# A change to a kernel

A Trainium2 kernel in Tile for eight cores. Each change is traced through the code before it is run; then its result is given, and at the end why.

## The inputs

From the reference program:

~~~python
D_MODEL = 1024
BATCH = 1
SEQ = 512
DEPTH = 2
N_META = 16
N_EVEN = (DEPTH + 1) // 2
N_ODD = DEPTH // 2
S5_WIDTH = D_MODEL // 2
S5_GROUP = 16
S5_GROUPS = S5_WIDTH // S5_GROUP
S5_STATE = 64
S5_DT_MIN = 0.001
S5_DT_MAX = 0.1
SB_HEAD_DIM = 64
SB_WIDTH = D_MODEL // 2
SB_HEADS = SB_WIDTH // SB_HEAD_DIM
SB_BLOCK = 128
HG_WIDTH = D_MODEL
HG_DK = 128
HG_HEADS = HG_WIDTH // HG_DK
HG_DV = HG_WIDTH // HG_HEADS
HG_CHUNK = 64
D_FF = 4 * D_MODEL
IN_AB = S5_WIDTH + 3 * SB_WIDTH
IN_C = 4 * HG_WIDTH
ALPHA = (2.0 * DEPTH) ** 0.25
BETA = (8.0 * DEPTH) ** -0.25
LN_EPS = 1e-5
RMS_EPS = 1e-6
kernel_name = 'hybrid_s5_stickbreak_hgrn2_deepnorm_meta'
~~~

The reference program's inputs, by name, type and shape, before any split over the cores:

~~~text
x: bfloat16 [1, 512, 1024]
meta: bfloat16 [16, 1024]
w_in_ab: bfloat16 [1, 1024, 2048]
s5_lam_re: bfloat16 [1, 32, 64]
s5_lam_im: bfloat16 [1, 32, 64]
s5_log_dt: bfloat16 [1, 32]
s5_b_re: bfloat16 [1, 32, 64, 16]
s5_b_im: bfloat16 [1, 32, 64, 16]
s5_c_re: bfloat16 [1, 32, 16, 64]
s5_c_im: bfloat16 [1, 32, 16, 64]
s5_d: bfloat16 [1, 32, 16]
s5_w_glu: bfloat16 [1, 512, 512]
s5_b_glu: bfloat16 [1, 512]
w_out_ab: bfloat16 [1, 1024, 1024]
w_in_c: bfloat16 [1, 1024, 4096]
hgrn_gamma: bfloat16 [2, 1024]
hgrn_norm_g: bfloat16 [1, 1024]
w_out_c: bfloat16 [1, 1024, 1024]
ln_mix_g: bfloat16 [2, 1024]
ln_mix_b: bfloat16 [2, 1024]
mlp_w_up: bfloat16 [2, 1024, 4096]
mlp_b_up: bfloat16 [2, 4096]
mlp_w_down: bfloat16 [2, 4096, 1024]
mlp_b_down: bfloat16 [2, 1024]
ln_mlp_g: bfloat16 [2, 1024]
ln_mlp_b: bfloat16 [2, 1024]
~~~

## The kernel

This version passes the check below. Parts that the changes do not touch are left out, as marked.

~~~python
import math
from concourse import mybir
import concourse.bass as bass
F32 = mybir.dt.float32
BF = mybir.dt.bfloat16
AF = mybir.ActivationFunctionType
ALU = mybir.AluOpType
A8 = ("core_a", "core_b", "hbm")
GROUPS = [list(range(8))]
ALPHA = (2.0 * 2) ** 0.25
TWO_PI = 2.0 * math.pi
MAGIC = 1.5 * 2.0 ** 23
def input_shard_spec():
    return {
        "x": (None, A8, None),
        "meta": (A8, None),
        "s5_lam_re": (None, A8, None),
        "s5_lam_im": (None, A8, None),
        "s5_log_dt": (None, A8),
        "s5_b_re": (None, A8, None, None),
        "s5_b_im": (None, A8, None, None),
        "s5_c_re": (None, A8, None, None),
# ... lines 23 to 30 left out
def kernel(tc, ins, outs):
    nc = tc.nc
    V, S, P, T = nc.vector, nc.scalar, nc.gpsimd, nc.tensor
    out = outs[0]
    ctx = []
    def enter(cm):
        ctx.append(cm)
        return cm.__enter__()
    sb = enter(tc.sbuf_pool(name="sb", bufs=1))
    pp = enter(tc.psum_pool(name="pp", bufs=8))
    def t(name, shape, dt=F32, tag=None, bufs=1):
        if tag:
            return sb.tile(shape, dt, name=name, tag=tag, bufs=bufs)
        return sb.tile(shape, dt, name=name)
    def ps(shape, dt=F32):
        return pp.tile(shape, dt, name="ps", tag="ps")
    def bc(ap, shape, axis):
        return ap.unsqueeze(axis).to_broadcast(shape)
    NT = (34, 32)
# ... lines 50 to 56 left out
    mR = [t(f"mR{a}", [128, 8, 32], BF) for a in range(2)]
    fin = [hB[a][:, 0:2048].rearrange("p (r f) -> p r f", r=8) for a in range(2)]
    def hview(tile_, nt):
        return tile_[:, 0:64 * nt].rearrange("p (r k j) -> p r k j", r=8, k=8)
    cc = enter(tc.collective(
        replica_groups=GROUPS, sems=18,
        shared_outs=[x[:] for x in [hT0, yR, oR] + hA + hB + rcv + mR]))
    sems = list(cc.sems)
    def gather(dst, src, pat="R p f -> S p R f"):
        sem = sems.pop()
        inc = cc.remote_dma_broadcast_einops(dst, src, remote_sem=sem, repeat=pat)
        cc.wait_inc(sem, inc, acquire=[dst])
    def exchange(dst, src, pat="R p S f -> S p R f"):
        sem = sems.pop()
        inc = cc.remote_dma_broadcast_einops(dst, src, remote_sem=sem, rearrange=pat)
        cc.wait_inc(sem, inc, acquire=[dst])
# ... lines 73 to 75 left out
    S.dma_start(out=x_own[64:66, :], in_=ins["meta"][:, :])
# ... lines 77 to 80 left out
    def load_ab(n, i):
        return nc.sync.dma_start(out=wab[:, :, n], in_=wab_in[:, :, i, bass.ds(pid * 64, 64)])
# ... lines 83 to 85 left out
    S.dma_start(out=prow[0:4, 0:64], in_=ins["s5_lam_re"][0])
    S.dma_start(out=prow[4:8, 0:64], in_=ins["s5_lam_im"][0])
    ldt = t("ldt", [128, 4], BF)
    S.dma_start(out=ldt[:], in_=ins["s5_log_dt"][0:1, :].to_broadcast([128, 4]))
# ... lines 90 to 104 left out
    def queued(d):
        if len(loads) >= 2:
            tc.add_manual_dep(d.ins, loads[-2].ins.name, sync_dep, reason="bounded weight queue")
        loads.append(d)
    def load_rows(dst, src, n, step):
        for k in range(0, n, step):
            queued(nc.sync.dma_start(out=dst[:, k:k + step], in_=src.rearrange("(k p) f -> p k f", p=128)[:, k:k + step]))
    ones = t("ones", [128, 128], BF)
    V.memset(ones[:], 1.0)
    ident = t("ident", [128, 128], BF)
    P.affine_select(out=ident[:], in_=ones[:], pattern=[[-1, 128]], compare_op=ALU.is_equal,
                    fill=0.0, base=0, channel_multiplier=1)
    NJ = 17
# ... lines 118 to 124 left out
    onesd = t("onesd", [128, 128], BF)
# ... lines 126 to 129 left out
    P.affine_select(out=negL[:], in_=negones[:], pattern=[[-1, 128]], compare_op=ALU.is_ge,
                    fill=0.0, base=0, channel_multiplier=1)
# ... lines 132 to 134 left out
    P.affine_select(out=negm[:], in_=zer[:], pattern=[[1, 128]], compare_op=ALU.is_gt,
                    fill=-1e30, base=0, channel_multiplier=-1)
    causal = t("causal", [128, 128], BF)
    P.affine_select(out=causal[:], in_=ones[:], pattern=[[1, 128]], compare_op=ALU.is_ge,
                    fill=0.0, base=0, channel_multiplier=-1)
    eps_ln = t("eps_ln", [128, 1])
# ... lines 141 to 157 left out
        V.tensor_scalar(out=hb0[0][:, 4 * kh:4 * kh + 4, 32:34], in0=p0[:, :, 64:66], scalar1=ALPHA, scalar2=None,
                        op0=ALU.mult)
    warm = t("warm", [128, 512], BF)
    V.memset(warm[:], 0.0)
    def keep_warm(n, cols=512):
        w_ps = ps([128, cols])
        for _ in range(n):
            w_last = T.matmul(w_ps[:], lhsT=ident[:], rhs=warm[:, 0:cols], start=True, stop=True)
        return w_last
# ... lines 167 to 184 left out
    P2 = t("P2", [128, 4, 66], BF)
    P.memset(P1[:, :, 0:1], 0.0)
    P.memset(P2[:, :, 0:1], 0.0)
    G = t("G", [128, 4, 15, 16], BF)
# ... lines 189 to 192 left out
        P.tensor_scalar(out=hb0[a][:, :, 0:32].rearrange("p (h k) j -> p h k j", h=2),
                        in0=hv[:, :, bass.ds(pb, 1), 0:128].rearrange("p h b (k j) -> p h (b k) j", j=32),
                        scalar1=ALPHA, scalar2=None, op0=ALU.mult)
# ... lines 196 to 198 left out
    row = {}
# ... lines 200 to 202 left out
        row[nm] = at
# ... lines 204 to 209 left out
    at += 2
    nc.sync.dma_start(out=vrow[at:at + 1, :], in_=ins["hgrn_norm_g"][:, :])
    row["norm_g"] = at
    at += 1
    NV = at
    bglu = t("bglu", [1, 512], BF)
    nc.sync.dma_start(out=bglu[:], in_=ins["s5_b_glu"][:, :])
    brow = t("brow", [1, 1024], BF)
    nc.sync.dma_start(out=brow[:], in_=ins["ln_mlp_b"][1:2, :])
    load_rows(wup[0], ins["mlp_w_up"][0], 8, 4)
    load_rows(wdn[0], ins["mlp_w_down"][0], 4, 1)
    wc_in = ins["w_in_c"][0].rearrange("(k p) (t c) -> p k t c", p=128, t=4)
    for i in (1, 3, 2, 0):
        for k in (0, 4):
            queued(nc.sync.dma_start(out=wc[:, k:k + 4, i], in_=wc_in[:, k:k + 4, i, bass.ds(pid * 128, 128)]))
    load_rows(wup[1], ins["mlp_w_up"][1], 8, 2)
    load_rows(wdn[1], ins["mlp_w_down"][1], 4, 1)
# ... lines 227 to 234 left out
    S.activation(out=dt[:], in_=ldt[:], func=AF.Exp)
    ea = t("ea", [128, NJ, 4])
    av = t("av", [128, 4])
    V.tensor_tensor(out=av[:], in0=lre, in1=dt[:], op=ALU.mult)
    qv = t("qv", [128, 4])
    V.tensor_tensor(out=qv[:], in0=lim, in1=dt[:], op=ALU.mult)
    V.tensor_scalar(out=qv[:], in0=qv[:], scalar1=1.0 / TWO_PI, scalar2=None, op0=ALU.mult)
    sh = [128, NJ, 4]
    V.tensor_tensor(out=ea[:], in0=bc(jj[:], sh, 2), in1=bc(av[:], sh, 1), op=ALU.mult)
    S.activation(out=ea[:], in_=ea[:], func=AF.Exp)
    th = t("th", [128, 4])
    S.activation(out=th[:], in_=av[:], func=AF.Tanh, scale=0.5)
# ... lines 247 to 249 left out
    def frac(dst, src, shape, nm):
        rnd = t("rnd_" + nm, shape, tag="X2", bufs=5)
        V.tensor_scalar(out=rnd[:], in0=src, scalar1=MAGIC, scalar2=MAGIC, op0=ALU.add, op1=ALU.subtract)
        return V.tensor_tensor(out=dst, in0=src, in1=rnd[:], op=ALU.subtract)
    tr = t("tr", [128, 35, 4])
    V.tensor_tensor(out=tr[:, 0:NJ], in0=bc(jj[:], sh, 2), in1=bc(qv[:], sh, 1), op=ALU.mult)
    V.tensor_scalar(out=tr[:, NJ:2 * NJ], in0=tr[:, 0:NJ], scalar1=0.25, scalar2=None, op0=ALU.add)
    V.tensor_scalar(out=tr[:, 34], in0=qv[:], scalar1=0.5, scalar2=None, op0=ALU.mult)
    frac(tr[:], tr[:], [128, 35, 4], "j")
    sc_ = t("sc_", [128, 35, 4])
    S.activation(out=sc_[:], in_=tr[:], func=AF.Sin, scale=TWO_PI)
    rt = t("rt", [128, 2, 4, 66], tag="X2", bufs=5)
    V.tensor_tensor(out=rt[:, 0], in0=bc(tr[:, 8], [128, 4, 66], 2), in1=bc(cidx[:], [128, 4, 66], 1), op=ALU.mult)
    V.tensor_scalar(out=rt[:, 1], in0=rt[:, 0], scalar1=0.25, scalar2=None, op0=ALU.add)
# ... lines 264 to 266 left out
    sinT, cosT = rot[:, 0], rot[:, 1]
    def vt(nm, a, b, op):
        o = t(nm, [128, 4])
        V.tensor_tensor(out=o[:], in0=a, in1=b, op=op)
        return o[:]
    omt = t("omt", [128, 4])
    V.tensor_scalar(out=omt[:], in0=th[:], scalar1=-0.5, scalar2=0.5, op0=ALU.mult, op1=ALU.add)
# ... lines 274 to 279 left out
    V.scalar_tensor_tensor(out=nre[:], in0=n2, scalar=-2.0, in1=n1, op0=ALU.mult, op1=ALU.add)
# ... lines 281 to 294 left out
    cim_op = V.tensor_tensor(out=cim_t[:], in0=a6, in1=inv[:], op=ALU.mult)
    cim = cim_t[:]
    pc = t("pc", [128, NJ, 4])
    V.tensor_tensor(out=pc[:], in0=ea[:], in1=sc_[:, NJ:2 * NJ], op=ALU.mult)
# ... lines 299 to 301 left out
    def xin(k):
        return hv[:, k // 4, :, 32 * (k % 4):32 * (k % 4) + 32]
    def min_(k):
        return hv[:, k // 4, :, 128 + k % 4]
    uT = t("uT", [64, 528], BF, tag="X1", bufs=16)
    qT = t("qT", [64, 528], BF, tag="X1", bufs=16)
    kT = t("kT", [64, 528], BF, tag="X1", bufs=16)
    vT = t("vT", [128, 528], BF, tag="X1", bufs=16)
    m_ps = [ps([128, 16]) for _ in range(2)]
    k_acts = []
    def project(p):
        for hf in range(2):
            j_ps = ps([128, 256])
            for k in range(8):
                last = T.matmul(j_ps[:], lhsT=wab[:, k, 2 * p:2 * p + 2, :], rhs=xin(k)[:, 8 * hf:8 * hf + 8],
                                start=(k == 0), stop=(k == 7))
            cs = slice(16 + 256 * hf, 272 + 256 * hf)
            if p == 0:
                with tc.issue_after(rot_act.ins):
                    S.activation(out=qT[:, cs], in_=j_ps[0:64, :], func=AF.Copy, scale=0.125)
                    k_acts.append(S.copy(kT[:, cs], j_ps[64:128, :]))
            else:
                with tc.issue_after(cim_op.ins):
                    V.tensor_copy(uT[:, cs], j_ps[0:64, :])
                    if hf == 0:
                        V.tensor_copy(vT[64:128, cs], j_ps[64:128, :])
                    else:
                        with tc.issue_after(k_acts[-1].ins):
                            S.copy(vT[64:128, cs], j_ps[64:128, :])
        for k in range(8):
            last = T.matmul(m_ps[p][:], lhsT=wab[:, k, 2 * p:2 * p + 2, :], rhs=min_(k), start=(k == 0), stop=(k == 7))
        if p == 0:
          with tc.issue_after(cim_op.ins):
            V.tensor_scalar(out=qT[:, 0:16], in0=m_ps[0][0:64, :], scalar1=0.125, scalar2=None, op0=ALU.mult)
            V.tensor_copy(kT[:, 0:16], m_ps[0][64:128, :])
        else:
            V.tensor_copy(uT[:, 0:16], m_ps[1][0:64, :])
            V.tensor_copy(vT[64:128, 0:16], m_ps[1][64:128, :])
        return last
    qk_last = project(0)
    with tc.issue_after(k_acts[-1].ins):
        S.preload_act_table_set("softplus")
    with tc.issue_after(rt_op.ins):
        cr2 = t("cr2", [64, 2, 128], BF)
        V.tensor_copy(cr2[:, 0, 0:64], crow[:, 0:64])
        V.tensor_scalar(out=cr2[:, 0, 64:128], in0=crow[:, 64:128], scalar1=-1.0, scalar2=None, op0=ALU.mult)
        V.tensor_scalar(out=cr2[:, 1, 0:64], in0=crow[:, 64:128], scalar1=-1.0, scalar2=None, op0=ALU.mult)
        V.tensor_scalar(out=cr2[:, 1, 64:128], in0=crow[:, 0:64], scalar1=-1.0, scalar2=None, op0=ALU.mult)
        c_ps = ps([128, 2, 64], BF)
        with tc.issue_after(qk_last.ins):
            for i in range(2):
                T.transpose(c_ps[:, i, :], cr2[:, i, :], ident[0:64, 0:64])
        cst = t("cst", [128, 2, 4, 16], BF)
        V.tensor_copy(cst[:], c_ps[:].rearrange("p i (g c) -> p i g c", g=4))
        cf = t("cf", [128, 2, 4, 16])
        V.tensor_copy(cf[:], c_ps[:].rearrange("p i (g c) -> p i g c", g=4))
        drep = t("drep", [4, 8, 16], BF)
        V.tensor_copy(drep[:], drow[:].unsqueeze(1).to_broadcast([4, 8, 16]))
        d_ps = ps([128, 4], BF)
        with tc.issue_after(qk_last.ins):
            cd_last = T.transpose(d_ps[:], drep[:], ident[0:4, 0:4])
        dcol = t("dcol", [128, 4])
        V.tensor_copy(dcol[:], d_ps[:])
        bsw = t("bsw", [128, 4, 16])
        V.tensor_scalar(out=bsw[0:64], in0=bst[64:128], scalar1=-1.0, scalar2=None, op0=ALU.mult)
        V.tensor_copy(bsw[64:128], bst[0:64])
    with tc.issue_after(cd_last.ins):
        uv_last = project(1)
    sh3 = [128, 4, 16]
    bbs = t("bbs", sh3)
    bbw = t("bbw", sh3)
    tmp = t("tmpb", sh3)
    V.tensor_tensor(out=bbs[:], in0=bst[:], in1=bc(cre, sh3, 2), op=ALU.mult)
    V.tensor_tensor(out=tmp[:], in0=bsw[:], in1=bc(cim, sh3, 2), op=ALU.mult)
    V.tensor_tensor(out=bbs[:], in0=bbs[:], in1=tmp[:], op=ALU.add)
    V.tensor_tensor(out=bbw[:], in0=bsw[:], in1=bc(cre, sh3, 2), op=ALU.mult)
    tmp2 = t("tmpb2", sh3)
    V.tensor_tensor(out=tmp2[:], in0=bst[:], in1=bc(cim, sh3, 2), op=ALU.mult)
    V.tensor_tensor(out=bbw[:], in0=bbw[:], in1=tmp2[:], op=ALU.subtract)
    zb = [ps([128, 512]) for _ in range(4)]
    zreg = {0: zb[0][:, 0:512], 1: zb[1][:, 0:384], 3: zb[1][:, 384:512], 2: zb[2][:, 0:256],
            "mm": zb[2][0:16, 256:272], "mx": zb[3][0:16, 0:512]}
    def score(kt):
        T.matmul(zreg[kt], lhsT=kT[:, 16 + 128 * kt:144 + 128 * kt], rhs=qT[:, 16 + 128 * kt:528], start=(kt != 3), stop=False,
                 skip_group_check=True)
        T.matmul(zreg[kt][:, 0:128], lhsT=ident[:], rhs=negm[:], start=False, stop=True, skip_group_check=True)
    with tc.issue_after(uv_last.ins):
# ... lines 389 to 401 left out
    def banks(fn):
        fn(wt[1][:], sp[1][:], zb[1][:])
        fn(wreg[2], spreg[2], zreg[2])
        fn(wt[0][:], sp[0][:], zb[0][:])
        fn(wreg["mx"], spreg["mx"], zreg["mx"])
        fn(wreg["mm"], spreg["mm"], zreg["mm"])
# ... lines 408 to 412 left out
    def per_group(ap):
        return ap.unsqueeze(2).to_broadcast(big)
    def per_power(ap):
        return ap.rearrange("p j g -> p g j").unsqueeze(3).to_broadcast(big)
    ga = t("ga", big, tag="X2", bufs=5)
    gb = t("gb", big, tag="X2", bufs=5)
    V.tensor_tensor(out=ga[:], in0=per_group(bbs[:]), in1=per_power(pc[:, 9:17]), op=ALU.mult)
    V.tensor_tensor(out=gb[:], in0=per_group(bbw[:]), in1=per_power(psn[:, 9:17]), op=ALU.mult)
    V.tensor_tensor(out=G[:, :, 0:8, :], in0=ga[:], in1=gb[:], op=ALU.add)
    F1 = t("F1", [128, 4, 8, 16], BF, tag="X1", bufs=16)
    F2 = t("F2", [128, 4, 8, 16], BF, tag="X1", bufs=16)
    fa = [t(f"fa{i}", big, tag="X2", bufs=5) for i in range(4)]
    P.tensor_tensor(out=fa[0][:], in0=per_group(cf[:, 0]), in1=per_power(pc[:, 1:9]), op=ALU.mult)
    P.tensor_tensor(out=fa[1][:], in0=per_group(cf[:, 1]), in1=per_power(psn[:, 1:9]), op=ALU.mult)
    P.tensor_tensor(out=F1[:], in0=fa[0][:], in1=fa[1][:], op=ALU.add)
    P.tensor_tensor(out=fa[2][:], in0=per_group(cf[:, 1]), in1=per_power(pc[:, 1:9]), op=ALU.mult)
    P.tensor_tensor(out=fa[3][:], in0=per_group(cf[:, 0]), in1=per_power(psn[:, 1:9]), op=ALU.mult)
    P.tensor_tensor(out=F2[:], in0=fa[2][:], in1=fa[3][:], op=ALU.subtract)
# ... lines 431 to 445 left out
    V.tensor_scalar(out=xb[:, :, 1, 64:128], in0=g_ps[:, :, 0:64], scalar1=-1.0, scalar2=None, op0=ALU.mult)
# ... lines 447 to 455 left out
    t_ps = ps([128, 4, 8, 16])
# ... lines 457 to 468 left out
    V.tensor_tensor(out=r1[:], in0=X_ps[:], in1=cosT, op=ALU.mult)
    V.tensor_tensor(out=r2[:], in0=Xs_ps[:], in1=sinT, op=ALU.mult)
    V.tensor_tensor(out=r1[:], in0=r1[:], in1=r2[:], op=ALU.add)
    W = t("W", [128, 4, 66], tag="X1", bufs=16)
    V.tensor_tensor_scan(out=W[:].rearrange("p g c -> p (g c)"), data0=r8[:].rearrange("p g c -> p (g c)"),
                         data1=r1[:].rearrange("p g c -> p (g c)"), initial=0.0, op0=ALU.mult, op1=ALU.add)
    V.tensor_tensor(out=P1[:, :, 1:66], in0=W[:, :, 0:65], in1=cosT[:, :, 0:65], op=ALU.mult)
    V.tensor_tensor(out=P2[:, :, 1:66], in0=W[:, :, 0:65], in1=sinT[:, :, 0:65], op=ALU.mult)
    toep = t("toep", [128, 4, 128], BF, tag="X1", bufs=16)
    for g in range(4):
        V.scalar_tensor_tensor(out=toep[:, g], in0=ident[:], scalar=dcol[:, g:g + 1],
                               in1=t_ps[:, g].rearrange("p i c -> p (i c)"), op0=ALU.mult, op1=ALU.add)
    def logw(kt):
        srcs = list(range(kt, 4))
        for n, k2 in enumerate(srcs):
            o0 = 128 * (k2 - kt)
            last = T.matmul(zreg[kt][:, o0:], lhsT=(negL if k2 == kt else negones)[:], rhs=spreg[k2], start=False,
                            stop=(n == len(srcs) - 1), skip_group_check=True)
        return last
    with tc.issue_after(X_last.ins):
# ... lines 489 to 493 left out
        for k2 in range(4):
            lw = T.matmul(zreg["mx"][:, 128 * k2:], lhsT=negones[:, 0:16], rhs=spreg[k2], start=False, stop=False,
                          skip_group_check=True)
        lw = T.matmul(zreg["mx"], lhsT=negL[0:16, 0:16], rhs=spreg["mx"], start=False, stop=True, skip_group_check=True)
    yc_ps = ps([128, 4, 66])
    with tc.issue_after(lw.ins):
     for g in range(4):
        T.matmul(yc_ps[:, g, :], lhsT=toep[:, g, :], rhs=uc[:, g, :], start=True, stop=False)
        T.matmul(yc_ps[:, g, :], lhsT=F1[:, g], rhs=P1[:, g, :], start=False, stop=False)
        yc_last = T.matmul(yc_ps[:, g, :], lhsT=F2[:, g], rhs=P2[:, g, :], start=False, stop=True)
    exps = []
    banks(lambda w, s, z: exps.append(S.activation(out=w, in_=z, func=AF.Exp)))
# ... lines 506 to 512 left out
        o_last = T.matmul(o_ps[:], lhsT=vm[:], rhs=wreg["mx"], start=False, stop=True, skip_group_check=True)
# ... lines 514 to 522 left out
        S.activation(out=yc[:], in_=yc_ps[:], func=AF.Gelu_apprx_tanh)
    yb = t("yb", [64, 8, 66], BF, tag="X1", bufs=16)
    for ih in range(2):
# ... lines 526 to 535 left out
        for c in range(2):
            S.copy(yb[:, 4 * c + 2 * ih:4 * c + 2 * ih + 2, 32:34],
                   y_ps[:, :, c].rearrange("p (r n) -> p r n", n=2))
    exchange(yR[0:64], yb[:])
    vc_ps = ps([128, 128], BF)
    with tc.issue_after(y_last.ins):
        T.transpose(vc_ps[:, 0:NV], vrow[0:NV, :], ident[0:NV, 0:NV])
    vc = t("vc", [128, NV])
    vcb = t("vcb", [128, NV], BF)
    with tc.issue_after(yb_last.ins):
        V.tensor_copy(vc[:], vc_ps[:, 0:NV])
        vcb_op = V.tensor_copy(vcb[:], vc_ps[:, 0:NV])
    def col(nm, l, n=8):
        return vc[:, row[nm] + l * n: row[nm] + (l + 1) * n]
    def fold(w, n, gname, bname, l, nm, hooks=None):
        f_ps = ps([128, n])
# ... lines 552 to 565 left out
    bup = []
    def fold_up(l, hooks=None):
        o, f_last, s_last = fold(lambda k: wup[l][:, k, :], 4, "ln_mix_g", "ln_mix_b", l, f"up{l}", hooks)
        V.tensor_tensor(out=o[:], in0=o[:], in1=col("mlp_b_up", l, 4), op=ALU.add)
        bup.append(o)
        return f_last, s_last
    def proj_start(w, rhs, ks, nt, hb):
        xs = []
        for hh in range(2):
            x_ps = ps([128, 4, nt])
            T.matmul(x_ps[:], lhsT=ident[:], rhs=hb[:, 4 * hh:4 * hh + 4], start=True, stop=False, skip_group_check=True)
            xs.append(x_ps)
        last = proj_add(xs, w, rhs, ks, False)
        return xs, last
    def proj_add(xs, w, rhs, ks, stop=True):
        for hh in range(2):
            for mm in range(4):
                m = 4 * hh + mm
                for k in ks:
                    last = T.matmul(xs[hh][:, mm, :], lhsT=w[:, k, 128 * m:128 * m + 128], rhs=rhs(k), start=False,
                                    stop=(stop and k == ks[-1]), skip_group_check=True)
        return last
    JS = [slice(0, 34), slice(34, 66)]
    gl_ps = ps([128, 4, 66])
    with tc.issue_after(y_last.ins):
        for m in range(4):
            b_last = T.matmul(gl_ps[:, m, :], lhsT=bglu[:, 128 * m:128 * m + 128], rhs=ones[0:1, 0:66],
                              start=(m == 0), stop=False, skip_group_check=True)
    with tc.issue_after(b_last.ins), tc.issue_after(vcb_op.ins):
        f_last, s_last = fold_up(0, {
            2: lambda: V.tensor_copy(oR[64:128, 0:8:2, :], oR[0:64, 1:8:2, :]),
            5: lambda: V.tensor_copy(yR[64:128, 0:8:2, :], yR[0:64, 1:8:2, :])})
    x0 = []
    for a in range(2):
        with tc.issue_after(f_last.ins):
            xs, f_last = proj_start(wout, lambda k: oR[:, 2 * (k - 4), JS[a]], range(4, 8), NT[a], hb0[a][:])
        x0.append(xs)
    with tc.issue_after(f_last.ins):
        for m in range(4):
            for k in range(4):
# ... lines 606 to 608 left out
    V.tensor_scalar(out=yh[:], in0=yR[:, 0:8:2, :], scalar1=0.5, scalar2=None, op0=ALU.mult)
# ... lines 610 to 612 left out
    ao_op = V.scalar_tensor_tensor(out=ao[:], in0=gt[:], scalar=1.0, in1=yh[:], op0=ALU.add, op1=ALU.mult)
# ... lines 614 to 625 left out
                V.tensor_scalar(out=b_[:], in0=col("ln_mlp_b", l), scalar1=ALPHA, scalar2=None, op0=ALU.mult)
            rg[nm, l], rb[nm, l] = g_, b_
    def norm(xs, nt, send):
        shp = [128, 8, nt]
        st = t("nst", [128, 2, 8, nt], BF, tag="nst", bufs=2)
        V.tensor_copy(st[:, 0, 0:4], xs[0][:])
        V.tensor_tensor(out=st[:, 1, 0:4], in0=st[:, 0, 0:4], in1=st[:, 0, 0:4], op=ALU.mult)
        S.copy(st[:, 0, 4:8], xs[1][:])
        S.activation(out=st[:, 1, 4:8], in_=xs[1][:], func=AF.Square)
        s_ps = ps([128, 2, nt])
        for k in range(8):
            last = T.matmul(s_ps[:], lhsT=onesd[:], rhs=st[:, :, k, :], start=(k == 0), stop=(k == 7))
        mean = t("mean", [128, nt], tag="nmean", bufs=2)
        V.tensor_copy(mean[:], s_ps[:, 0])
        msq = t("msq", [128, nt], tag="nmsq", bufs=2)
        V.tensor_tensor(out=msq[:], in0=mean[:], in1=mean[:], op=ALU.mult)
        var = t("var", [128, nt], tag="nvar", bufs=2)
        V.tensor_tensor(out=var[:], in0=s_ps[:, 1], in1=msq[:], op=ALU.subtract)
        rstd = t("rstd", [128, nt], tag="nrstd", bufs=2)
        S.activation(out=rstd[:], in_=var[:], func=AF.Ln, bias=eps_ln[:])
        S.activation(out=rstd[:], in_=rstd[:], func=AF.Exp, scale=-0.5)
        d = t("d", shp, tag="nd", bufs=2)
        for hh in range(2):
            V.tensor_tensor(out=d[:, 4 * hh:4 * hh + 4], in0=xs[hh][:], in1=bc(mean[:], [128, 4, nt], 1), op=ALU.subtract)
        V.tensor_tensor(out=send, in0=d[:], in1=bc(rstd[:], shp, 1), op=ALU.mult)
        return last
    def residual(send, hbn, key, n):
        rs = [128, 8, n]
        r_ = t("r_", rs, tag="nr", bufs=2)
        P.tensor_tensor(out=r_[:], in0=send[:, :, 0:n], in1=bc(rg[key][:], rs, 2), op=ALU.mult)
        P.tensor_tensor(out=hbn, in0=r_[:], in1=bc(rb[key][:], rs, 2), op=ALU.add)
    def mlp_up(l, a, nt):
        w = 8 * nt
        hT = hview(hA[a], nt)
        hid = t(f"hid{a}", [128, 4, w], BF, tag=f"hid{a}", bufs=1)
        for m in range(4):
            up = ps([128, w])
            for k in range(8):
                last = T.matmul(up[:], lhsT=wup[l][:, k, 128 * m:128 * m + 128], rhs=hT[:, :, k, :],
                                start=(k == 0), stop=(k == 7))
            rl = sb.tile([128, w], F32, name=f"rl{l}", tag="rl", bufs=3)
            S.activation(out=rl[:], in_=up[:], func=AF.Relu, bias=bup[l][:, m:m + 1])
            V.tensor_tensor(out=hid[:, m, :], in0=rl[:], in1=rl[:], op=ALU.mult)
        return hid, last
    def mlp_down(l, a, nt, hid):
        w = 8 * nt
        part = t(f"part{a}", [128, 8, 8, nt], BF, tag=f"part{a}", bufs=1)
        for m in range(8):
            dn = ps([128, w])
            for f in range(4):
                last = T.matmul(dn[:], lhsT=wdn[l][:, f, 128 * m:128 * m + 128], rhs=hid[:, f, :],
                                start=(f == 0), stop=(f == 3))
            dst = part[:, :, m, :]
            (S.copy if m % 2 else V.tensor_copy)(dst, dn[:].rearrange("p (r j) -> p r j", j=nt))
        exchange(rcv[a][:, 0:64 * nt].rearrange("p (r f) -> p r f", r=8), part[:].rearrange("p r m j -> p r (m j)"))
        return last
    def summed(a, nt, hb):
        xs = []
        rc = rcv[a][:, 0:64 * nt].rearrange("p (r k j) -> p r k j", r=8, k=8)
        for hh in range(2):
            x_ps = ps([128, 4, nt])
            hs = slice(4 * hh, 4 * hh + 4)
            T.matmul(x_ps[:], lhsT=ident[:], rhs=hb[:, hs], start=True, stop=False, skip_group_check=True)
            for r in range(8):
                T.matmul(x_ps[:], lhsT=ident[:], rhs=rc[:, r, hs], start=False, stop=(r == 7), skip_group_check=True)
            xs.append(x_ps)
        return xs
    def out_proj(w, rhs, nt, hb):
        return proj_start(w, rhs, range(8), nt, hb)[0]
    hb1 = [t(f"hb1{a}", [128, 8, NT[a]], BF) for a in range(2)]
    hb2 = [t(f"hb2{a}", [128, 8, 32], BF) for a in range(2)]
    hb3 = [t(f"hb3{a}", [128, 8, 32], BF) for a in range(2)]
    def agather(dst, s, nt):
        gather(dst[:, 0:64 * nt].rearrange("p (r f) -> p r f", r=8), s.rearrange("p k j -> p (k j)"))
    def mix0(a):
        nt = NT[a]
        x_ps = x0[a]
        proj_add(x_ps, wout, lambda k: ao[:, k, JS[a]], range(4))
        s = t("send", [128, 8, nt], BF, tag=f"nsend{a}", bufs=2)
        last = norm(x_ps, nt, s[:])
        agather(hA[a], s[:], nt)
        residual(s, hb1[a][:], ("ln_mix", 0), nt)
        return last
    def ffn0(a):
        nt = NT[a]
        x_ps = summed(a, nt, hb1[a][:])
        s = t("send", [128, 8, nt], BF, tag=f"nsend{a}", bufs=2)
        norm(x_ps, nt, s[:])
        agather(hB[a], s[:], nt)
        residual(s, hb2[a][:], ("ln_mlp", 0), 32)
    def mix1(a):
        x_ps = out_proj(woc, lambda k: mR[a][:, k, :], 32, hb2[a][:])
        s = t("send", [128, 8, 32], BF, tag=f"nsend{a}", bufs=2)
        norm(x_ps, 32, s[:])
        agather(hA[a], s[:], 32)
        residual(s, hb3[a][:], ("ln_mix", 1), 32)
    def hgrn_consts():
        g0 = vc[:, row["gamma"]:row["gamma"] + 1]
        g1 = vc[:, row["gamma"] + 1:row["gamma"] + 2]
        gm = t("gm", [128, 2])
        gmax = t("gmax", [128, 1])
        with tc.issue_after(ao_op.ins):
            V.tensor_tensor(out=gmax[:], in0=g0, in1=g1, op=ALU.max)
        V.tensor_scalar(out=gm[:], in0=vc[:, row["gamma"]:row["gamma"] + 2], scalar1=gmax[:], scalar2=None,
                        op0=ALU.subtract)
        ge = t("ge", [128, 2])
        with tc.issue_after(glu_act.ins):
            S.activation(out=ge[:], in_=gm[:], func=AF.Exp)
        gs_ = t("gs_", [128, 1])
        V.tensor_tensor(out=gs_[:], in0=ge[:, 0:1], in1=ge[:, 1:2], op=ALU.add)
        gr = t("gr", [128, 1])
        V.reciprocal(gr[:], gs_[:])
        lb = t("lb", [128, 3])
        V.tensor_tensor(out=lb[:, 0:2], in0=ge[:], in1=bc(gr[:, 0], [128, 2], 1), op=ALU.mult)
        V.tensor_scalar(out=lb[:, 2:3], in0=lb[:, 0:1], scalar1=-1.0, scalar2=None, op0=ALU.mult)
        return lb
    states = []
    def hgrn_proj(a):
        nt = NT[a]
        lo = 0 if a == 0 else 16
        hT = hview(hB[a], nt)
        pj = {}
        for i in (1, 3, 2, 0):
            n = nt if i in (1, 2) else 32
            pj[i] = ps([128, 8, n])
            for k in range(8):
                last = T.matmul(pj[i][:], lhsT=wc[:, k, i, :], rhs=hT[:, :, k, 0:n], start=(k == 0), stop=(k == 7))
        return pj, last
    def hgrn(a, pj):
        lo = 0 if a == 0 else 16
        fg = t("fg", [128, 528], tag="X2", bufs=5)
        V.tensor_scalar(out=fg[:, 16:272].rearrange("p (r j) -> p r j", j=32), in0=pj[1][:, :, 0:32],
                        scalar1=bwc[:, 1:2], scalar2=-80.0, op0=ALU.add, op1=ALU.max)
        if a == 0:
            V.tensor_scalar(out=fg[:, 0:16].rearrange("p (r n) -> p r n", n=2), in0=pj[1][:, :, 32:34],
                            scalar1=bwc[:, 1:2], scalar2=-80.0, op0=ALU.add, op1=ALU.max)
        V.tensor_scalar(out=fg[:, 272:528].rearrange("p (r j) -> p r j", j=32), in0=pj[3][:],
                        scalar1=bwc[:, 3:4], scalar2=-80.0, op0=ALU.add, op1=ALU.max)
        isq = t("isq", [128, 272], BF, tag="isq", bufs=2)
        V.tensor_scalar(out=isq[:, 16:272].rearrange("p (r j) -> p r j", j=32), in0=pj[2][:, :, 0:32],
                        scalar1=bwc[:, 2:3], scalar2=None, op0=ALU.add)
# ... lines 767 to 873 left out
        V.tensor_tensor(out=mb[:], in0=og[:], in1=rr[:], op=ALU.mult)
        exchange(mR[a][:], mb[:].rearrange("p (r j) -> p r j", j=32))
    ov = out[0].rearrange("(a r p) (q d) -> a q p r d", a=2, p=32, q=4)
    def final(a):
        x_ps = summed(a, 32, hb3[a][:])
        n = t("nfin", [128, 8, 32], BF, tag="nfin", bufs=2)
        norm(x_ps, 32, n[:])
        f_ps = ps([128, 256])
        for q in range(4):
            T.matmul(f_ps[32 * q:32 * q + 32, :], lhsT=ones[0:1, 0:32], rhs=brow[:, 256 * q:256 * q + 256],
                     start=True, stop=False, skip_group_check=True)
            for k in range(2 * q, 2 * q + 2):
                T.matmul(f_ps[32 * q:32 * q + 32, 128 * (k % 2):128 * (k % 2) + 128], lhsT=n[:, k, :], rhs=diag[:, k, :],
                         start=False, stop=(k % 2 == 1), skip_group_check=True)
        fs = t("fs", [128, 256], BF, tag="fs", bufs=2)
        V.tensor_copy(fs[:, 0:128], f_ps[:, 0:128])
        S.copy(fs[:, 128:256], f_ps[:, 128:256])
        gather(fin[a], fs[:])
        for q in range(4):
            nc.sync.dma_start(out=ov[a, q], in_=fin[a][32 * q:32 * q + 32])
    def after(m):
        return tc.issue_after(m.ins)
    mix0(0)
    n01 = mix0(1)
    with after(n01):
        keep_warm(5)
    lb = hgrn_consts()
# ... lines 901 to 905 left out
    hid, u01 = mlp_up(0, 1, 32)
    with after(u01):
        ffn0(0)
    d01 = mlp_down(0, 1, 32, hid)
    with after(d01):
        fold_up(1)
    with after(d01):
        pj, p0_ = hgrn_proj(0)
    with after(p0_):
        ffn0(1)
    hgrn(0, pj)
    pj, p1_ = hgrn_proj(1)
    with after(p1_):
        mix1(0)
    hgrn(1, pj)
    hid, u10 = mlp_up(1, 0, 32)
    with after(u10):
        mix1(1)
    d10 = mlp_down(1, 0, 32, hid)
    diag = t("diag", [128, 8, 128], BF)
    gl = row["ln_mlp_g"] + 8
    for k in range(8):
        P.tensor_scalar(out=diag[:, k, :], in0=ident[:], scalar1=vc[:, gl + k:gl + k + 1], scalar2=None, op0=ALU.mult)
    with after(d10):
        hid, u11 = mlp_up(1, 1, 32)
    with after(u11):
        final(0)
    mlp_down(1, 1, 32, hid)
# ... lines 934 to 937 left out
~~~

## The check

Each version is built for the chip and then run in the instruction-level simulator with its race detector on. The run must end, and the outputs must be finite and agree with the reference within bounds. A version can fail by a data race, a semaphore race, a deadlock, NaN or inf, wrong values, a read of memory that it has not written, or a refusal by the build. The simulator fills memory that was never written with NaN and refuses most reads of bytes that still belong to an earlier tile. Tile gives a tile its slot at its first write; tiles of one tag take their slots in the order in which the code first writes them, while other ready work may be reordered; a deadlock over slots is found when the kernel is built.

## Change 1, to the kernel above

~~~diff
--- before.py
+++ after.py
@@ -59,7 +59,7 @@
     def hview(tile_, nt):
         return tile_[:, 0:64 * nt].rearrange("p (r k j) -> p r k j", r=8, k=8)
     cc = enter(tc.collective(
-        replica_groups=GROUPS, sems=18,
+        replica_groups=GROUPS, sems=20,
         shared_outs=[x[:] for x in [hT0, yR, oR] + hA + hB + rcv + mR]))
     sems = list(cc.sems)
     def gather(dst, src, pat="R p f -> S p R f"):
@@ -214,8 +214,9 @@
     NV = at
     bglu = t("bglu", [1, 512], BF)
     nc.sync.dma_start(out=bglu[:], in_=ins["s5_b_glu"][:, :])
-    brow = t("brow", [1, 1024], BF)
-    nc.sync.dma_start(out=brow[:], in_=ins["ln_mlp_b"][1:2, :])
+    gbrow = t("gbrow", [1, 2, 1024], BF)
+    nc.sync.dma_start(out=gbrow[:, 0], in_=ins["ln_mlp_g"][1:2, :])
+    nc.sync.dma_start(out=gbrow[:, 1], in_=ins["ln_mlp_b"][1:2, :])
     load_rows(wup[0], ins["mlp_w_up"][0], 8, 4)
     load_rows(wdn[0], ins["mlp_w_down"][0], 4, 1)
     wc_in = ins["w_in_c"][0].rearrange("(k p) (t c) -> p k t c", p=128, t=4)
@@ -309,6 +310,7 @@
     vT = t("vT", [128, 528], BF, tag="X1", bufs=16)
     m_ps = [ps([128, 16]) for _ in range(2)]
     k_acts = []
+    uv_dve = []
     def project(p):
         for hf in range(2):
             j_ps = ps([128, 256])
@@ -323,11 +325,8 @@
             else:
                 with tc.issue_after(cim_op.ins):
                     V.tensor_copy(uT[:, cs], j_ps[0:64, :])
-                    if hf == 0:
-                        V.tensor_copy(vT[64:128, cs], j_ps[64:128, :])
-                    else:
-                        with tc.issue_after(k_acts[-1].ins):
-                            S.copy(vT[64:128, cs], j_ps[64:128, :])
+                    with tc.issue_after(k_acts[-1].ins):
+                        S.copy(vT[64:128, cs], j_ps[64:128, :])
         for k in range(8):
             last = T.matmul(m_ps[p][:], lhsT=wab[:, k, 2 * p:2 * p + 2, :], rhs=min_(k), start=(k == 0), stop=(k == 7))
         if p == 0:
@@ -335,8 +334,9 @@
             V.tensor_scalar(out=qT[:, 0:16], in0=m_ps[0][0:64, :], scalar1=0.125, scalar2=None, op0=ALU.mult)
             V.tensor_copy(kT[:, 0:16], m_ps[0][64:128, :])
         else:
-            V.tensor_copy(uT[:, 0:16], m_ps[1][0:64, :])
-            V.tensor_copy(vT[64:128, 0:16], m_ps[1][64:128, :])
+            with tc.issue_after(cim_op.ins):
+                V.tensor_copy(uT[:, 0:16], m_ps[1][0:64, :])
+                uv_dve.append(V.tensor_copy(vT[64:128, 0:16], m_ps[1][64:128, :]))
         return last
     qk_last = project(0)
     with tc.issue_after(k_acts[-1].ins):
@@ -351,22 +351,24 @@
         with tc.issue_after(qk_last.ins):
             for i in range(2):
                 T.transpose(c_ps[:, i, :], cr2[:, i, :], ident[0:64, 0:64])
-        cst = t("cst", [128, 2, 4, 16], BF)
-        V.tensor_copy(cst[:], c_ps[:].rearrange("p i (g c) -> p i g c", g=4))
-        cf = t("cf", [128, 2, 4, 16])
-        V.tensor_copy(cf[:], c_ps[:].rearrange("p i (g c) -> p i g c", g=4))
         drep = t("drep", [4, 8, 16], BF)
         V.tensor_copy(drep[:], drow[:].unsqueeze(1).to_broadcast([4, 8, 16]))
         d_ps = ps([128, 4], BF)
         with tc.issue_after(qk_last.ins):
             cd_last = T.transpose(d_ps[:], drep[:], ident[0:4, 0:4])
-        dcol = t("dcol", [128, 4])
-        V.tensor_copy(dcol[:], d_ps[:])
         bsw = t("bsw", [128, 4, 16])
         V.tensor_scalar(out=bsw[0:64], in0=bst[64:128], scalar1=-1.0, scalar2=None, op0=ALU.mult)
         V.tensor_copy(bsw[64:128], bst[0:64])
     with tc.issue_after(cd_last.ins):
         uv_last = project(1)
+    bb_after = tc.issue_after(uv_dve[-1].ins)
+    bb_after.__enter__()
+    cst = t("cst", [128, 2, 4, 16], BF)
+    V.tensor_copy(cst[:], c_ps[:].rearrange("p i (g c) -> p i g c", g=4))
+    cf = t("cf", [128, 2, 4, 16])
+    V.tensor_copy(cf[:], c_ps[:].rearrange("p i (g c) -> p i g c", g=4))
+    dcol = t("dcol", [128, 4])
+    V.tensor_copy(dcol[:], d_ps[:])
     sh3 = [128, 4, 16]
     bbs = t("bbs", sh3)
     bbw = t("bbw", sh3)
@@ -378,6 +380,7 @@
     tmp2 = t("tmpb2", sh3)
     V.tensor_tensor(out=tmp2[:], in0=bst[:], in1=bc(cim, sh3, 2), op=ALU.mult)
     V.tensor_tensor(out=bbw[:], in0=bbw[:], in1=tmp2[:], op=ALU.subtract)
+    bb_after.__exit__(None, None, None)
     zb = [ps([128, 512]) for _ in range(4)]
     zreg = {0: zb[0][:, 0:512], 1: zb[1][:, 0:384], 3: zb[1][:, 384:512], 2: zb[2][:, 0:256],
             "mm": zb[2][0:16, 256:272], "mx": zb[3][0:16, 0:512]}
@@ -416,9 +419,12 @@
         return ap.rearrange("p j g -> p g j").unsqueeze(3).to_broadcast(big)
     ga = t("ga", big, tag="X2", bufs=5)
     gb = t("gb", big, tag="X2", bufs=5)
+    ga_after = tc.issue_after(uv_dve[-1].ins)
+    ga_after.__enter__()
     V.tensor_tensor(out=ga[:], in0=per_group(bbs[:]), in1=per_power(pc[:, 9:17]), op=ALU.mult)
     V.tensor_tensor(out=gb[:], in0=per_group(bbw[:]), in1=per_power(psn[:, 9:17]), op=ALU.mult)
     V.tensor_tensor(out=G[:, :, 0:8, :], in0=ga[:], in1=gb[:], op=ALU.add)
+    ga_after.__exit__(None, None, None)
     F1 = t("F1", [128, 4, 8, 16], BF, tag="X1", bufs=16)
     F2 = t("F2", [128, 4, 8, 16], BF, tag="X1", bufs=16)
     fa = [t(f"fa{i}", big, tag="X2", bufs=5) for i in range(4)]
@@ -473,11 +479,7 @@
     V.tensor_tensor_scan(out=W[:].rearrange("p g c -> p (g c)"), data0=r8[:].rearrange("p g c -> p (g c)"),
                          data1=r1[:].rearrange("p g c -> p (g c)"), initial=0.0, op0=ALU.mult, op1=ALU.add)
     V.tensor_tensor(out=P1[:, :, 1:66], in0=W[:, :, 0:65], in1=cosT[:, :, 0:65], op=ALU.mult)
-    V.tensor_tensor(out=P2[:, :, 1:66], in0=W[:, :, 0:65], in1=sinT[:, :, 0:65], op=ALU.mult)
-    toep = t("toep", [128, 4, 128], BF, tag="X1", bufs=16)
-    for g in range(4):
-        V.scalar_tensor_tensor(out=toep[:, g], in0=ident[:], scalar=dcol[:, g:g + 1],
-                               in1=t_ps[:, g].rearrange("p i c -> p (i c)"), op0=ALU.mult, op1=ALU.add)
+    p2_op = V.tensor_tensor(out=P2[:, :, 1:66], in0=W[:, :, 0:65], in1=sinT[:, :, 0:65], op=ALU.mult)
     def logw(kt):
         srcs = list(range(kt, 4))
         for n, k2 in enumerate(srcs):
@@ -495,6 +497,11 @@
             lw = T.matmul(zreg["mx"][:, 128 * k2:], lhsT=negones[:, 0:16], rhs=spreg[k2], start=False, stop=False,
                           skip_group_check=True)
         lw = T.matmul(zreg["mx"], lhsT=negL[0:16, 0:16], rhs=spreg["mx"], start=False, stop=True, skip_group_check=True)
+    toep = t("toep", [128, 4, 128], BF, tag="X1", bufs=16)
+    with tc.issue_after(p2_op.ins):
+     for g in range(4):
+        tp_op = V.scalar_tensor_tensor(out=toep[:, g], in0=ident[:], scalar=dcol[:, g:g + 1],
+                               in1=t_ps[:, g].rearrange("p i c -> p (i c)"), op0=ALU.mult, op1=ALU.add)
     yc_ps = ps([128, 4, 66])
     with tc.issue_after(lw.ins):
      for g in range(4):
@@ -538,11 +545,11 @@
                    y_ps[:, :, c].rearrange("p (r n) -> p r n", n=2))
     exchange(yR[0:64], yb[:])
     vc_ps = ps([128, 128], BF)
-    with tc.issue_after(y_last.ins):
+    with tc.issue_after(yc_last.ins):
         T.transpose(vc_ps[:, 0:NV], vrow[0:NV, :], ident[0:NV, 0:NV])
     vc = t("vc", [128, NV])
     vcb = t("vcb", [128, NV], BF)
-    with tc.issue_after(yb_last.ins):
+    with tc.issue_after(tp_op.ins):
         V.tensor_copy(vc[:], vc_ps[:, 0:NV])
         vcb_op = V.tensor_copy(vcb[:], vc_ps[:, 0:NV])
     def col(nm, l, n=8):
@@ -587,17 +594,17 @@
         return last
     JS = [slice(0, 34), slice(34, 66)]
     gl_ps = ps([128, 4, 66])
-    with tc.issue_after(y_last.ins):
+    with tc.issue_after(o_last.ins):
         for m in range(4):
             b_last = T.matmul(gl_ps[:, m, :], lhsT=bglu[:, 128 * m:128 * m + 128], rhs=ones[0:1, 0:66],
                               start=(m == 0), stop=False, skip_group_check=True)
-    with tc.issue_after(b_last.ins), tc.issue_after(vcb_op.ins):
+    with tc.issue_after(b_last.ins), tc.issue_after(yb_last.ins):
         f_last, s_last = fold_up(0, {
             2: lambda: V.tensor_copy(oR[64:128, 0:8:2, :], oR[0:64, 1:8:2, :]),
             5: lambda: V.tensor_copy(yR[64:128, 0:8:2, :], yR[0:64, 1:8:2, :])})
     x0 = []
     for a in range(2):
-        with tc.issue_after(f_last.ins):
+        with tc.issue_after(f_last.ins), tc.issue_after(y_last.ins):
             xs, f_last = proj_start(wout, lambda k: oR[:, 2 * (k - 4), JS[a]], range(4, 8), NT[a], hb0[a][:])
         x0.append(xs)
     with tc.issue_after(f_last.ins):
@@ -647,8 +654,10 @@
         d = t("d", shp, tag="nd", bufs=2)
         for hh in range(2):
             V.tensor_tensor(out=d[:, 4 * hh:4 * hh + 4], in0=xs[hh][:], in1=bc(mean[:], [128, 4, nt], 1), op=ALU.subtract)
-        V.tensor_tensor(out=send, in0=d[:], in1=bc(rstd[:], shp, 1), op=ALU.mult)
+        n_op = V.tensor_tensor(out=send, in0=d[:], in1=bc(rstd[:], shp, 1), op=ALU.mult)
+        n_dve.append(n_op)
         return last
+    n_dve = []
     def residual(send, hbn, key, n):
         rs = [128, 8, n]
         r_ = t("r_", rs, tag="nr", bufs=2)
@@ -679,6 +688,7 @@
             (S.copy if m % 2 else V.tensor_copy)(dst, dn[:].rearrange("p (r j) -> p r j", j=nt))
         exchange(rcv[a][:, 0:64 * nt].rearrange("p (r f) -> p r f", r=8), part[:].rearrange("p r m j -> p r (m j)"))
         return last
+    s_mm = []
     def summed(a, nt, hb):
         xs = []
         rc = rcv[a][:, 0:64 * nt].rearrange("p (r k j) -> p r k j", r=8, k=8)
@@ -687,7 +697,8 @@
             hs = slice(4 * hh, 4 * hh + 4)
             T.matmul(x_ps[:], lhsT=ident[:], rhs=hb[:, hs], start=True, stop=False, skip_group_check=True)
             for r in range(8):
-                T.matmul(x_ps[:], lhsT=ident[:], rhs=rc[:, r, hs], start=False, stop=(r == 7), skip_group_check=True)
+                s_mm.append(T.matmul(x_ps[:], lhsT=ident[:], rhs=rc[:, r, hs], start=False, stop=(r == 7),
+                                     skip_group_check=True))
             xs.append(x_ps)
         return xs
     def out_proj(w, rhs, nt, hb):
@@ -706,13 +717,15 @@
         agather(hA[a], s[:], nt)
         residual(s, hb1[a][:], ("ln_mix", 0), nt)
         return last
-    def ffn0(a):
+    def ffn0(a, x_ps=None):
         nt = NT[a]
-        x_ps = summed(a, nt, hb1[a][:])
+        if x_ps is None:
+            x_ps = summed(a, nt, hb1[a][:])
         s = t("send", [128, 8, nt], BF, tag=f"nsend{a}", bufs=2)
-        norm(x_ps, nt, s[:])
+        last = norm(x_ps, nt, s[:])
         agather(hB[a], s[:], nt)
         residual(s, hb2[a][:], ("ln_mlp", 0), 32)
+        return last
     def mix1(a):
         x_ps = out_proj(woc, lambda k: mR[a][:, k, :], 32, hb2[a][:])
         s = t("send", [128, 8, 32], BF, tag=f"nsend{a}", bufs=2)
@@ -724,7 +737,7 @@
         g1 = vc[:, row["gamma"] + 1:row["gamma"] + 2]
         gm = t("gm", [128, 2])
         gmax = t("gmax", [128, 1])
-        with tc.issue_after(ao_op.ins):
+        with tc.issue_after(n_dve[-1].ins):
             V.tensor_tensor(out=gmax[:], in0=g0, in1=g1, op=ALU.max)
         V.tensor_scalar(out=gm[:], in0=vc[:, row["gamma"]:row["gamma"] + 2], scalar1=gmax[:], scalar2=None,
                         op0=ALU.subtract)
@@ -740,17 +753,15 @@
         V.tensor_scalar(out=lb[:, 2:3], in0=lb[:, 0:1], scalar1=-1.0, scalar2=None, op0=ALU.mult)
         return lb
     states = []
-    def hgrn_proj(a):
+    def hgrn_proj(a, pj, idx):
         nt = NT[a]
-        lo = 0 if a == 0 else 16
         hT = hview(hB[a], nt)
-        pj = {}
-        for i in (1, 3, 2, 0):
+        for i in idx:
             n = nt if i in (1, 2) else 32
             pj[i] = ps([128, 8, n])
             for k in range(8):
                 last = T.matmul(pj[i][:], lhsT=wc[:, k, i, :], rhs=hT[:, :, k, 0:n], start=(k == 0), stop=(k == 7))
-        return pj, last
+        return last
     def hgrn(a, pj):
         lo = 0 if a == 0 else 16
         fg = t("fg", [128, 528], tag="X2", bufs=5)
@@ -874,23 +885,47 @@
         V.tensor_tensor(out=mb[:], in0=og[:], in1=rr[:], op=ALU.mult)
         exchange(mR[a][:], mb[:].rearrange("p (r j) -> p r j", j=32))
     ov = out[0].rearrange("(a r p) (q d) -> a q p r d", a=2, p=32, q=4)
+    def final_rows():
+        gb_ps = ps([128, 2, 256])
+        for q in range(4):
+            for n in range(2):
+                T.matmul(gb_ps[32 * q:32 * q + 32, n], lhsT=ones[0:1, 0:32], rhs=gbrow[:, n, 256 * q:256 * q + 256],
+                         start=(n == 0), stop=(n == 1), skip_group_check=True)
+        gb = t("gb_rows", [128, 2, 256])
+        V.tensor_copy(gb[:], gb_ps[:])
+        return gb
     def final(a):
-        x_ps = summed(a, 32, hb3[a][:])
-        n = t("nfin", [128, 8, 32], BF, tag="nfin", bufs=2)
-        norm(x_ps, 32, n[:])
+        xs = summed(a, 32, hb3[a][:])
+        st = t("nst", [128, 2, 8, 32], BF, tag="nst", bufs=2)
+        V.tensor_copy(st[:, 0, 0:4], xs[0][:])
+        V.tensor_tensor(out=st[:, 1, 0:4], in0=st[:, 0, 0:4], in1=st[:, 0, 0:4], op=ALU.mult)
+        S.copy(st[:, 0, 4:8], xs[1][:])
+        S.activation(out=st[:, 1, 4:8], in_=xs[1][:], func=AF.Square)
+        m_ps = ps([128, 2])
+        for n in range(2):
+            for k in range(8):
+                T.matmul(m_ps[:, n:n + 1], lhsT=bc(st[:, n, k, :], [128, 4, 32], 1), rhs=onesd[:, 0:1],
+                         start=(n == 0 and k == 0), stop=(k == 7), skip_group_check=True)
         f_ps = ps([128, 256])
         for q in range(4):
-            T.matmul(f_ps[32 * q:32 * q + 32, :], lhsT=ones[0:1, 0:32], rhs=brow[:, 256 * q:256 * q + 256],
-                     start=True, stop=False, skip_group_check=True)
             for k in range(2 * q, 2 * q + 2):
-                T.matmul(f_ps[32 * q:32 * q + 32, 128 * (k % 2):128 * (k % 2) + 128], lhsT=n[:, k, :], rhs=diag[:, k, :],
-                         start=False, stop=(k % 2 == 1), skip_group_check=True)
+                T.matmul(f_ps[32 * q:32 * q + 32, 128 * (k % 2):128 * (k % 2) + 128], lhsT=st[:, 0, k, :], rhs=ident[:],
+                         start=(k % 2 == 0), stop=(k % 2 == 1), skip_group_check=True)
+        mv = t("mv", [128, 4], tag="mv", bufs=2)
+        V.tensor_copy(mv[:, 0:2], m_ps[:])
+        V.tensor_tensor(out=mv[:, 2:3], in0=mv[:, 0:1], in1=mv[:, 0:1], op=ALU.mult)
+        V.tensor_tensor(out=mv[:, 3:4], in0=mv[:, 1:2], in1=mv[:, 2:3], op=ALU.subtract)
+        rs = t("rs", [128, 1], tag="rs", bufs=2)
+        S.activation(out=rs[:], in_=mv[:, 3:4], func=AF.Ln, bias=eps_ln[:])
+        S.activation(out=rs[:], in_=rs[:], func=AF.Exp, scale=-0.5)
+        xg = t("xg", [128, 256], tag="X1", bufs=16)
+        V.scalar_tensor_tensor(out=xg[:], in0=f_ps[:], scalar=mv[:, 0:1], in1=gb[:, 0], op0=ALU.subtract, op1=ALU.mult)
         fs = t("fs", [128, 256], BF, tag="fs", bufs=2)
-        V.tensor_copy(fs[:, 0:128], f_ps[:, 0:128])
-        S.copy(fs[:, 128:256], f_ps[:, 128:256])
-        gather(fin[a], fs[:])
-        for q in range(4):
-            nc.sync.dma_start(out=ov[a, q], in_=fin[a][32 * q:32 * q + 32])
+        V.scalar_tensor_tensor(out=fs[:], in0=xg[:], scalar=rs[:], in1=gb[:, 1], op0=ALU.mult, op1=ALU.add)
+        for h in range(2):
+            gather(fin[a][64 * h:64 * h + 64], fs[64 * h:64 * h + 64])
+            for q in range(2 * h, 2 * h + 2):
+                nc.sync.dma_start(out=ov[a, q], in_=fin[a][32 * q:32 * q + 32])
     def after(m):
         return tc.issue_after(m.ins)
     mix0(0)
@@ -908,13 +943,21 @@
         ffn0(0)
     d01 = mlp_down(0, 1, 32, hid)
     with after(d01):
-        fold_up(1)
-    with after(d01):
-        pj, p0_ = hgrn_proj(0)
-    with after(p0_):
-        ffn0(1)
+        fu1, _ = fold_up(1)
+    pj = {}
+    with after(fu1):
+        p_ = hgrn_proj(0, pj, (1, 3))
+    with after(p_):
+        x1 = summed(1, 32, hb1[1][:])
+    with after(s_mm[-1]):
+        p_ = hgrn_proj(0, pj, (2,))
+    with after(p_):
+        st_ = ffn0(1, x1)
+    with after(st_):
+        hgrn_proj(0, pj, (0,))
     hgrn(0, pj)
-    pj, p1_ = hgrn_proj(1)
+    pj = {}
+    p1_ = hgrn_proj(1, pj, (1, 3, 2, 0))
     with after(p1_):
         mix1(0)
     hgrn(1, pj)
@@ -922,10 +965,7 @@
     with after(u10):
         mix1(1)
     d10 = mlp_down(1, 0, 32, hid)
-    diag = t("diag", [128, 8, 128], BF)
-    gl = row["ln_mlp_g"] + 8
-    for k in range(8):
-        P.tensor_scalar(out=diag[:, k, :], in0=ident[:], scalar1=vc[:, gl + k:gl + k + 1], scalar2=None, op0=ALU.mult)
+    gb = final_rows()
     with after(d10):
         hid, u11 = mlp_up(1, 1, 32)
     with after(u11):
~~~

### Trace

1. Hunks in order.
- `sems=20` replaces 18.
- `brow` [1,1024] becomes `gbrow` [1,2,1024], filled by two sync DMAs.
- `project(1)`: both `vT` column copies go to ScalarE, the meta copies get an order edge, and `uv_dve` records the last one.
- `cst`, `cf` and `dcol` copies move behind `project(1)`. They, the `bbs`/`bbw` chain and the `ga`/`gb`/`G` ops are ordered behind `uv_dve[-1]`.
- `toep` (tag X1) moves behind the log-weight matmuls, ordered behind `p2_op`.
- `vc_ps`, `gl_ps`, `fold_up(0)` and `proj_start` get new order anchors.
- `norm` records `n_dve`, `summed` records `s_mm`, and `ffn0` takes `x_ps` and returns `last`.
- `hgrn_consts` is anchored on `n_dve[-1]`. `hgrn_proj` takes `pj` and `idx` and is issued in pieces.
- `final` is rewritten: row statistics in `m_ps`, transposed data in `f_ps`, new `mv`, `rs`, `xg`, `gb_rows`, and two gathers per half. `diag`, `brow` and `nfin` go.

2. Semaphores. Each `gather` or `exchange` does `sems.pop()`. `final` held one gather and now holds two (h=0, 1). With `final(0)` printed and the second call evidently among lines 934 to 937, the need rises by two, and the list rises 18 to 20. Every transfer still has a semaphore of its own, so no increment can satisfy another wait.

3. The half gathers. h=0: destination `fin[a][0:64]`, source `fs[0:64]`, then DMAs for q=0, 1 read rows 0:32 and 32:64. h=1: rows 64:128, then q=2, 3 read 64:96 and 96:128. Each output DMA reads only rows acquired by the wait of its own half. Could a remote core overwrite `hB[a]` while this core still reads it in `hgrn_proj`? A sender reaches `final(a)` only after receiving every core's `mlp_down(1, a)` part. That part follows from this core's `mR` exchange, which used all four projections, the separately issued `(0,)` included. The dataflow orders the read before the overwrite.

4. `gbrow`. Both halves are written by DMAs before `final_rows`. `ln_mlp_b` was already loaded as [1,1024] from row 1 into a BF tile, and `ln_mlp_g` row 1 is loaded the same way. In `final_rows`, q=0: n=0 writes `gb_ps[0:32, 0]` with start, n=1 writes `gb_ps[0:32, 1]` without. The Trainium skill (PSUM page) says a first matmul clears the bits over the whole bank in the quadrants it writes, and that a later one without the flag overwrites where the bit is clear. So n=1 overwrites. For q=3 the quadrant is 96:128, untouched by the others. The tile is 2*256*4 = 2048 bytes, one bank.

5. Name `gb`. The kernel first binds `gb` to an X2 tile, and `final` reads the enclosing name. Which object does it see? `gb = final_rows()` executes before `final(0)` is called, so it sees `gb_rows`; inside `final_rows` the name is local. Earlier uses of the X2 `gb` were traced already.

6. Row statistics. `bc(st[:, n, k, :], [128, 4, 32], 1)` repeats 32 token columns four times, giving 128 stationary columns; column 32r+j is token j. The moving operand is `onesd[:, 0:1]`, one column. `norm` uses `onesd` as stationary and takes `s_ps` as mean and mean square, so its column holds the averaging constant. First trip n=0,k=0 starts and clears all four quadrants; k=1..7 add in column 0. At n=1,k=0 there is no start, column 1 has a clear bit, and it overwrites; k=1..7 add; n=1,k=7 is last. The column-0 group is complete before column 1 begins, so no bit is lost. Three-dimensional stationary operands already occur as `wab[:, k, 2 * p:2 * p + 2, :]`; the zero step repeats a read and leaves dim 0 alone as the partition step.

7. `f_ps`. q=0: k=0 writes rows 0:32, columns 0:128 with start; k=1 writes columns 128:256 without start onto clear bits. q=3: k=6 and k=7 in rows 96:128. The product `st.T @ ident` puts token j on row 32q+j and feature 256q+128(k%2)+d in its column. `gb` holds features 256q.. on the same rows, and `m_ps` holds token j's statistics on row 32q+j. All three agree with the `ov` layout that the old `f_ps` used.

8. Arithmetic. `mv[:, 2:3]` is mean squared, `mv[:, 3:4]` the variance, and `rs` the inverse root by Ln and Exp, as in `norm`. `xg` = (x - mean)*gamma and `fs` = xg*rs + beta. `xg` takes one PSUM input (`f_ps`) with `gb` and the scalar in SBUF, within the VectorE rule of one PSUM tensor. The old path rounded the normalised value to bf16; the new one rounds x before subtracting. Residuals and sends were already bf16, so the added error is of the same size.

9. Space. `gbrow` adds 2048 bytes and `gb_rows` 2048; `diag` gives back 2048 and the two `nfin` slots 1024; `mv` and `rs` are tiny. Growth is about 1 KiB and the total cannot be formed. `xg` is 1024 bytes in an X1 slot of at least 1056 (`W`), so that tag does not grow.

10. PSUM slots near the projections, in first-write order: two `j_ps`, `m_ps[0]`, `c_ps`, `d_ps`, two `j_ps`, `m_ps[1]`: eight. `c_ps` and `d_ps` now stay until copies behind `uv_dve[-1]`. Can those copies wait on something needing their slots? `uv_dve[-1]` needs `m_ps[1]`, the eighth tile, which fits even if nothing of these eight has been freed. The `zb` tiles come afterwards and wait for releases depending only on VectorE and ScalarE work already fed. No cycle.

11. Moved `toep`. It follows `P2` on VectorE and reads `t_ps`, `dcol` and `ident`, all written earlier; `yc_ps` matmuls still follow it in code. `t_ps` still frees without needing `yc_ps`. No other X1 first write is printed between the old and the new place; lines 489 to 493 are left out.

12. Anchors in the glue. `vc_ps` goes behind `yc_last`, its copies behind `tp_op`: both sources are earlier in code. `gl_ps` goes behind `o_last`, and `fold_up(0)` behind `yb_last`; `fold` is partly left out but gets its `vc`/`vcb` data through tracked reads. The hooks still copy `oR` and `yR` after their `wait_inc`. `proj_start` only gains an edge on TensorE. All edges point backwards.

13. The split hgrn stage. Edges: `fu1` then pj[1], pj[3]; then `x1`, two tiles; then pj[2] behind `s_mm[-1]`; then `ffn0(1, x1)` with `s_ps`; then pj[0] behind `st_`. Live at most: 4+2+1 = 7, as in the old order of four projections, two sums and `s_ps`. `x1` waits for the `rcv[1]` exchange, whose sends come from `mlp_down(0, 1)` already issued, so other cores never need this core's pj[2]. `hgrn(0, pj)` is called with all four keys present, and a fresh `pj = {}` precedes chunk 1.

14. Other names. `n_dve` is bound before any call of `norm`, and `mix0` fills it before `hgrn_consts`. `s_mm` is filled by `x1`. `after` takes `m.ins`, which a matmul result has. `fold_up` returns the pair that is unpacked.

15. Weighing. No printed line gives a race, cycle, stale read or wrong layout. The riskiest new access is the column-1 accumulation in `m_ps` without a start of its own; `start=(n == 0 and k == 0)` closes it by clearing the bits for the whole bank. Residual risk lies in the broadcast stationary operand, in gathers based at partition 64 and in left-out lines. The forecast is that the version passes.

Verdict before the run: it passes the check (chance of passing: 85 in 100).

### Result

The version was refused by the build.

~~~text
AssertionError: matmul: the stationary operand (lhsT) lowers to [[512, 128], [0, 4], [1, 32]], which must be a [K, M] pattern with exactly one free dimension (got 3 dims including the partition dim); slice or rearrange lhsT so its free dims merge (the compiler back end: "RHS AP can only have one free dimension")
~~~

## Trying a fix

The message refuses the stationary operand of the row-statistics matmul in `final`, cleared by step 6. `lhsT=bc(st[:, n, k, :], [128, 4, 32], 1)` lowers to `[[512, 128], [0, 4], [1, 32]]`: 512 elements is one partition's row of `st` (2*8*32), `[0, 4]` the fourfold repeat, `[1, 32]` the tokens. A step of 0 followed by 32 tokens of step 1 cannot merge into one free dimension, which would need an outer step of 32. Step 6 compared it with `wab[:, k, 2 * p:2 * p + 2, :]`, whose two adjacent blocks do merge. The repair has to put each token's mean and mean square on four row blocks without a repeated stationary operand. Four matmuls with `st[:, n, k, :]` into rows `32 * q:32 * q + 32` do so, in the form that `f_ps` uses, and need no replicated tile. No other printed stationary operand uses `bc`.

~~~diff
--- before.py
+++ after.py
@@ -905,6 +905,7 @@
         for n in range(2):
             for k in range(8):
-                T.matmul(m_ps[:, n:n + 1], lhsT=bc(st[:, n, k, :], [128, 4, 32], 1), rhs=onesd[:, 0:1],
-                         start=(n == 0 and k == 0), stop=(k == 7), skip_group_check=True)
+                for q in range(4):
+                    T.matmul(m_ps[32 * q:32 * q + 32, n:n + 1], lhsT=st[:, n, k, :], rhs=onesd[:, 0:1],
+                             start=(n == 0 and k == 0), stop=(k == 7), skip_group_check=True)
         f_ps = ps([128, 256])
         for q in range(4):
~~~

`st[:, n, k, :]` is 32 adjacent columns, so one free dimension remains. At `n == 0 and k == 0` each of the four matmuls clears its own quadrant; column 1 then overwrites at its first write and adds afterwards. All 128 rows of both columns are written before `mv` reads them. Tiles and semaphores stay at their counts. What remains is a second fault behind the refusal, chiefly the half gathers at partition 64 or the SBUF total. Chance of passing: 84 in 100.

The patched version passed the check.

The run confirms that plain `st[:, n, k, :]` operands lower and that the four row blocks give values within bounds; the patched version was not run on a chip. The patch cures the fault for the check and undoes no part of the change. It gives up the single matmul per `n` and `k`: 64 small ones replace 16. A dense fourfold copy of `st` would be another place to mend, untried here.

## Why change 1 failed

The deciding rule is in the build's message: in a plain matmul, one without `perf_mode=DoubleRow`, a stationary operand has exactly one free dimension once its dimensions are merged. Two of more than one element each merge only where the outer step is the inner count times the inner step, which a repeat outside a step-1 run, as here, does not meet. Before the change `norm` and `final` kept to it: `norm` had `onesd[:]` stationary and `st[:, :, k, :]` moving, and `final` had the plain slice `n[:, k, :]` stationary.

On a chip. The build refuses this version, so no program exists and nothing reaches a chip.

The trace in hindsight. Step 6 went wrong. It passed the broadcast operand with "Three-dimensional stationary operands already occur as `wab[:, k, 2 * p:2 * p + 2, :]`; the zero step repeats a read". It compared the number of indexed dimensions and checked only that dim 0 stays the partition step; it did not ask whether the free dimensions merge. The kernel before the change builds with the `wab` operand, so that operand does lower to one free dimension: its two blocks of 64 are likely adjacent, though the line that allocates `wab` is left out. Writing out both patterns would have separated them.

Step 15 named the broadcast stationary operand as residual risk but ranked the `m_ps` accumulation above it. That accumulation was sound: the patched version keeps its start condition, now once per quadrant, and passes.

Of the other risks in step 15, the gathers based at partition 64 are unchanged in the patched version and pass the check. Step 9 holds as well, and the patch allocates nothing new.

To carry over. When a change gives a matmul a broadcast or rearranged `lhsT`, write out its step and count pairs and test whether the free dimensions merge into one; a step-0 dimension outside a step-1 run does not, whatever rank other stationary operands are written with.
